# A change to a kernel

A Trainium2 kernel in raw Bass. Each change is traced through the code before it is run; then its result is given, and at the end why.

## The inputs

From the reference program:

~~~python
D_MODEL = 1024
BATCH = 1
SEQ = 1024
DEPTH = 1
DEC_BATCH = 1
DEC_SEQ = 64
PAST_LEN = 512
CHUNK = 64
D_MIX = D_MODEL
D_POOL = D_MIX // 2
D_CONV = D_MIX - D_POOL
POOL_WINDOWS = (2, 4, 8, 16)
N_POOL_GROUPS = len(POOL_WINDOWS)
POOL_GROUP_DIM = D_POOL // N_POOL_GROUPS
POOL_STATE = max(POOL_WINDOWS) - 1
CONV_WIDTH = 31
CONV_STATE = CONV_WIDTH - 1
D_IN = D_POOL + 2 * D_CONV
N_EXPERT_GROUPS = 4
EXPERTS_PER_GROUP = 8
N_EXPERTS = N_EXPERT_GROUPS * EXPERTS_PER_GROUP
TOP_K = 2
D_FF_EXPERT = D_MODEL // 2
MOE_BLOCK = 128
EPS = 1e-6
kernel_name = "hybrid_pool_conformer_hmoe_stream_step"
_drawn_inputs = setup_inputs
def setup_inputs(seed: int = 0) -> dict:
    key = jax.random.key(seed)
    ks = jax.random.split(key, 24)
    f32 = jnp.float32
    nrm = lambda k, shp, s: jax.random.normal(k, shp, f32) * s
    L = DEPTH
    return {
        "x_prompt": nrm(ks[0], (BATCH, SEQ, D_MODEL), 1.0),
        "x_sample": nrm(ks[1], (DEC_BATCH, DEC_SEQ, D_MODEL), 1.0),
        "state_pool": nrm(ks[2], (L, DEC_BATCH, POOL_STATE, D_POOL), 1.0),
        "state_conv": nrm(ks[3], (L, DEC_BATCH, CONV_STATE, D_CONV), 0.5),
        "norm1_g": 1.0 + nrm(ks[4], (L, D_MODEL), 0.02),
        "w_in": nrm(ks[5], (L, D_MODEL, D_IN), D_MODEL ** -0.5),
        "pool_lin": nrm(ks[6], (L, N_POOL_GROUPS, POOL_GROUP_DIM, POOL_GROUP_DIM), POOL_GROUP_DIM ** -0.5),
        "pool_scale": 1.0 + nrm(ks[7], (L, D_POOL), 0.02),
        "conv_dw": nrm(ks[8], (L, CONV_WIDTH, D_CONV), CONV_WIDTH ** -0.5),
        "conv_dw_b": nrm(ks[9], (L, D_CONV), 0.02),
        "conv_ln_g": 1.0 + nrm(ks[10], (L, D_CONV), 0.02),
        "conv_ln_b": nrm(ks[11], (L, D_CONV), 0.02),
        "w_out": nrm(ks[12], (L, D_MIX, D_MODEL), D_MIX ** -0.5),
        "b_out": nrm(ks[13], (L, D_MODEL), 0.02),
        "norm2_g": 1.0 + nrm(ks[14], (L, D_MODEL), 0.02),
        "w_rg": nrm(ks[15], (L, D_MODEL, N_EXPERT_GROUPS), D_MODEL ** -0.5),
        "b_rg": nrm(ks[16], (L, N_EXPERT_GROUPS), 0.01),
        "w_re": nrm(ks[17], (L, N_EXPERT_GROUPS, D_MODEL, EXPERTS_PER_GROUP), D_MODEL ** -0.5),
        "b_re": nrm(ks[18], (L, N_EXPERT_GROUPS, EXPERTS_PER_GROUP), 0.01),
        "w_eg": nrm(ks[19], (L, N_EXPERTS, D_MODEL, D_FF_EXPERT), D_MODEL ** -0.5),
        "w_eu": nrm(ks[20], (L, N_EXPERTS, D_MODEL, D_FF_EXPERT), D_MODEL ** -0.5),
        "w_ed": nrm(ks[21], (L, N_EXPERTS, D_FF_EXPERT, D_MODEL), D_FF_EXPERT ** -0.5),
        "norm_f_g": 1.0 + nrm(ks[22], (D_MODEL,), 0.02),
    }
def setup_inputs(seed=0):
    import zlib
    import numpy as np
    out = dict(_drawn_inputs(seed))
    spreads = {}
    factors = {'conv_ln_g': 13.426,
     'conv_ln_b': 15.115,
     'b_rg': 58.931,
     'b_re': 18.763,
     'norm_f_g': 22.449,
     'pool_scale': 13.129,
     'norm1_g': 2.686,
     'conv_dw_b': 2.741,
     'b_out': 5.922,
     'norm2_g': 6.252}
    for name, (base, spread) in spreads.items():
        noise = np.random.default_rng([zlib.crc32(name.encode()), seed]).standard_normal(out[name].shape)
        drawn = base * np.exp(spread * noise) if base else spread * noise
        out[name] = __import__('jax').numpy.asarray(drawn.astype(out[name].dtype))
    for name, factor in factors.items():
        out[name] = (out[name] * factor).astype(out[name].dtype)
    return out
~~~

## The kernel

This version passes the check below. Parts that the changes do not touch are left out, as marked.

~~~python
from contextlib import ExitStack
import concourse.bass as bass
from concourse import mybir
F32 = mybir.dt.float32
F32R = mybir.dt.float32r
I32 = mybir.dt.int32
U32 = mybir.dt.uint32
ALU = mybir.AluOpType
ACT = mybir.ActivationFunctionType
AX_X = mybir.AxisListType.X
P = 128
BANK = 512
# ... lines 13 to 15 left out
def trunk_kernel(nc, x_prompt, x_sample, state_pool, state_conv, norm1_g, w_in, pool_lin, pool_scale,
# ... lines 17 to 20 left out
    SEQ, D = x_prompt.shape[1], x_prompt.shape[2]
    DEC = x_sample.shape[1]
    KD = D // P
    PS, DPOOL = state_pool.shape[2], state_pool.shape[3]
    CS, DCONV = state_conv.shape[2], state_conv.shape[3]
    TAPS = CS + 1
    NG = pool_lin.shape[1]
    NC = DCONV // P
    GROUPS, PER = w_re.shape[1], w_re.shape[3]
    E = GROUPS * PER
    FF = w_eg.shape[3]
    KF = FF // P
    T = SEQ + DEC
# ... lines 34 to 40 left out
    VW = CS + SEQ + CS + DEC
    HW_ = VW - CS
    UW = PS + SEQ + PS + DEC
# ... lines 44 to 46 left out
    with ctx:
        def sb(name, shape, dt=F32):
            return ctx.enter_context(nc.sbuf_tensor(name, shape, dt))
        def sem(name):
            return ctx.enter_context(nc.semaphore(name))
        hm_dram = nc.dram_tensor("hm_scratch", [T, D], F32).ap()
        x2_dram = nc.dram_tensor("x2_scratch", [T, D], F32).ap()
        y2_dram = nc.dram_tensor("y2_scratch", [2 * T, D], F32).ap()
        big = sb("big", [P, 2 * KD * T], F32R)
        ring = sb("ring", [P, 4 * D], F32R)
        hTr = sb("hTr", [P, 2 * FF], F32R)
        xT_h = big[:, 0:KD * T].rearrange("p (k t) -> p k t", k=KD)
        xT_l = big[:, KD * T:2 * KD * T].rearrange("p (k t) -> p k t", k=KD)
        wo_h = big[:, 0:KD * D].rearrange("p (k n) -> p k n", k=KD)
        wo_l = big[:, KD * D:2 * KD * D].rearrange("p (k n) -> p k n", k=KD)
        HP = 2048
        we_h = [big[:, s * 2 * HP:s * 2 * HP + HP] for s in range(4)]
        we_l = [big[:, s * 2 * HP + HP:(s + 1) * 2 * HP] for s in range(4)]
        part_h = [ring[:, s * 2 * D:s * 2 * D + D].rearrange("p (k n) -> p k n", k=KD) for s in range(2)]
        part_l = [ring[:, s * 2 * D + D:(s + 1) * 2 * D].rearrange("p (k n) -> p k n", k=KD) for s in range(2)]
        hT_h = hTr[:, 0:FF].rearrange("p (k n) -> p k n", k=KF)
        hT_l = hTr[:, FF:2 * FF].rearrange("p (k n) -> p k n", k=KF)
        SZ_V, SZ_U, SZ_H = NC * VW, NG * UW, NC * HW_
        SZ_S1, SZ_S2, SZ_X, SZ_W, SZ_T = 2 * UW, 2112, 2 * D, 3 * D, D
        arena = sb("arena", [P, SZ_V + SZ_U + SZ_H + SZ_S1 + SZ_S2 + SZ_X + SZ_W + SZ_T])
        at = [0]
# ... lines 73 to 80 stand in the diff
        win = [r_s1[:, 0:UW], r_s1[:, UW:2 * UW]]
        ln_sd = [win[1][:, 0:BANK], r_w[:, 0:BANK], r_w[:, BANK:BANK + DEC]]
        hm = [r_s1[:, 0:D], r_s1[:, D:2 * D]]
        junk = r_s2[:, 0:D]
# ... lines 85 to 91 stand in the diff
        prod_t = r_s2[:, D + 2 * NT * E:D + 2 * NT * E + 2 * E].rearrange("p (k e) -> p k e", e=E)
        prod = r_s2[:, 0:2 * NT * E].rearrange("p (s e) -> p s e", e=E)
        assert 2 * T < 4096 and NT == KD + 1 and 2 * KD * (T - D) >= KD * P and SEQ == KD * P
        hots = ([big[:, 2 * KD * D + i * P:2 * KD * D + (i + 1) * P] for i in range(KD)] +
                [hTr[:, i * P:(i + 1) * P] for i in range(KD)] +
                [ring[:, 3 * D + i * P:3 * D + (i + 1) * P] for i in range(2 * NT - 2 * KD)])
        hot_b = ring[:, 2 * D:2 * D + 2 * NT * NBLK].rearrange("p (s b) -> p s b", b=NBLK)
        xt = [r_x[:, 0:D], r_x[:, D:2 * D]]
        xa = (xt + [r_h[:, i * D:(i + 1) * D] for i in range(4)] + [r_u[:, i * D:(i + 1) * D] for i in range(4)])[:NT]
        w_raw = [r_w[:, s * D:(s + 1) * D] for s in range(3)]
# ... lines 102 to 108 stand in the diff
        hid = [r_s2[:, 0:FF], r_s2[:, FF:2 * FF]]
        FB = 7
        x_in = [arena[:, s * D:(s + 1) * D] for s in range(FB)]
        y_in = [arena[:, FB * D + s * 2 * D:FB * D + (s + 1) * 2 * D] for s in range(FB)]
        gf_bc = arena[:, 3 * FB * D:(3 * FB + 1) * D]
        junk_f = arena[:, (3 * FB + 1) * D:(3 * FB + 2) * D]
# ... lines 115 to 118 left out
        iota_i = r_s1[:, BANK:BANK + P].bitcast(I32)
        iota = sb("iota", [P, P])
        grp = sb("grp", [P, E])
        tok_i = r_s1[:, BANK + P:BANK + P + 2 * NT].bitcast(I32)
# ... lines 123 to 125 left out
        NROW = TAPS + 4 + PS + CS
        rows = r_s1[0:NROW, 0:BANK]
        cols = sb("cols", [P, NC, NROW])
        R_B, R_LG, R_LB, R_SC = TAPS, TAPS + 1, TAPS + 2, TAPS + 3
        R_SP, R_SV = TAPS + 4, TAPS + 4 + PS
        plin = sb("plin", [P, NG, P])
# ... lines 132 to 145 left out
        gdif = sb("gdif", [P, NT, GROUPS])
        edif = sb("edif", [P, NT])
        gates = sb("gates", [P, 2, NT])
        gtmp = sb("gtmp", [P, 2, NT])
        pref = sb("pref", [P, NT + 1, E])
        rk_n = sb("rk_n", [P, E])
        cum = [sb("cum0", [P, 16 + E]), sb("cum1", [P, 16 + E])]
# ... lines 153 to 167 left out
        z_ps = [banks(0, 3), banks(3, 3)]
# ... lines 169 to 182 left out
        const_done = sem("const_done")
        rows_in, g1_in, consts_in, rows_tr, cols_done = map(sem, ("rows_in", "g1_in", "consts_in", "rows_tr", "cols_done"))
        xt_in = [sem("xt_in0"), sem("xt_in1")]
        xa_in = [sem(f"xa_in{t}") for t in range(NT)]
        wo_in = [sem(f"wo_in{s}") for s in range(4)]
        w_in_s = [sem(f"w_raw_in{s}") for s in range(3)]
        sum1_done, sd1_done, rs1_done, xs_done, xtr_done, xh_done, xl_done = map(sem, (
            "sum1_done", "sd1_done", "rs1_done", "xs_done", "xtr_done", "xh_done", "xl_done"))
        wh_done, wl_done, z_done, sg_done, v_done, u_done, pad_done = map(sem, (
            "wh_done", "wl_done", "z_done", "sg_done", "v_done", "u_done", "pad_done"))
        conv_step, conv_done, st_tr, st_done, st_out, win_step, d_done, pl_done, yp_done = map(sem, (
            "conv_step", "conv_done", "st_tr", "st_done", "st_out", "win_step", "d_done", "pl_done", "yp_done"))
        mean_done, cen_done, sq_done, var_done, lnsd_done, lnrs_done, nrm_done, mix_done = map(sem, (
            "mean_done", "cen_done", "sq_done", "var_done", "lnsd_done", "lnrs_done", "nrm_done", "mix_done"))
        mh_done, ml_done, out_done, xb_done, x2_done, sum2_done, sd2_done, rs2_done, hm_done = map(sem, (
            "mh_done", "ml_done", "out_done", "xb_done", "x2_done", "sum2_done", "sd2_done", "rs2_done", "hm_done"))
        x2_out = [sem("x2_out0"), sem("x2_out1")]
        hm_out = [sem("hm_out0"), sem("hm_out1")]
        hmtr_done, hmT_done, lg_done, lg_read, rt_step, rt_done, exp_done = map(sem, (
# ... lines 202 to 208 stand in the diff
        xe_tr, xe_high, xe_low, silu_done, act_done, h_tr, h_high, h_low, ye_done, cur_done, zero_done = map(sem, (
            "xe_tr", "xe_high", "xe_low", "silu_done", "act_done", "h_tr", "h_high", "h_low", "ye_done", "cur_done",
            "zero_done"))
        f_x = [sem(f"f_x{s}") for s in range(FB)]
        f_in = [sem(f"f_in{s}") for s in range(FB)]
        gf_in, f_acc, f_sum, f_sd, f_rs, f_y = map(sem, ("gf_in", "f_acc", "f_sum", "f_sd", "f_rs", "f_y"))
# ... lines 215 to 220 stand in the diff
        KINDS = [("gate", 0), ("value", 0), ("gate", 1), ("value", 1), ("gate", 2), ("value", 2), ("pool", 3),
                 ("gate", 3), ("value", 3), ("pool", 2), ("pool", 1), ("pool", 0)]
        CHUNKS = [{"pool": 0, "value": DPOOL, "gate": DPOOL + DCONV}[kind] + c * P for kind, c in KINDS]
# ... lines 224 to 231 stand in the diff
        def hc_at(tok):
            return tok if tok < SEQ else tok + CS
# ... lines 234 to 239 stand in the diff
            return (low_pool if n in POOL_PIECES else low_dve), len(mine), mine.index(n) + 1
        def wait_low(eng, j, n):
            s, per, k = low_count(n % NP)
            eng.wait_ge(s, j * per + (per if n >= 0 else 0) + k)
# ... lines 244 to 255 left out
        def _(sp):
# ... lines 257 to 263 left out
            for src in (conv_dw[0], conv_dw_b, conv_ln_g, conv_ln_b, pool_scale, state_pool[0, 0], state_conv[0, 0]):
                n = src.shape[0]
                sp.dma_start(rows[r0:r0 + n, :], src).then_inc(rows_in, 16)
                r0 += n
            def load_w_in(j):
                if j >= 3:
                    sp.wait_ge(wl_done, j - 2)
                src = w_in[0, :, CHUNKS[j]:CHUNKS[j] + P].rearrange("(k p) n -> p k n", p=P)
                sp.dma_start(w_raw[j % 3].rearrange("p (k n) -> p k n", k=KD), src).then_inc(w_in_s[j % 3], 16)
# ... lines 273 to 304 left out
            for s in range(4):
                sp.wait_ge(st_done, s + 1)
                sp.dma_start(dst[s], states[0:(CS if s < 2 else PS), s, :]).then_inc(st_out, 16)
# ... lines 308 to 310 left out
            sp.wait_ge(help_done, TAPS)
# ... lines 312 to 325 left out
            def weights(j, overflow):
                if overflow:
                    e = [sp.value_load(eob[0:1, bass.ds(2 * j + b - E, 1)], min_val=0, max_val=E - 1) for b in (0, 1)]
                else:
                    e = [2 * j, 2 * j + 1]
# ... lines 331 to 338 stand in the diff
            for s in range(2):
                sp.wait_ge(x2_out[s], 16 * len(range(s, NT, 2)))
# ... lines 341 to 361 left out
            sp.wait_ge(st_out, 64)
# ... lines 363 to 365 left out
        def _(act):
            act.sem_inc(high_done, NP)
            act.sem_inc(silu_done, 2)
            act.sem_inc(ye_done, 2)
            def w_high(j):
# ... lines 371 to 373 left out
                act.activation(part_h[j % 2], w_raw[j % 3].rearrange("p (k n) -> p k n", k=KD), ACT.Copy).then_inc(wh_done, 1)
            def wo_high(k):
                act.wait_ge(wo_in[k % 4], 16 * (k // 4 + 1))
                act.wait_ge(z_done, NCH)
                act.activation(wo_h[:, k, :], wo_raw[k % 4], ACT.Copy).then_inc(wh_done, 1)
            def x_high(t):
                act.wait_ge(xtr_done, t + 1)
                act.activation(xT_h[:, :, t * P:t * P + ROWS[t]], xa_ps[t % 2][:, :, 0:ROWS[t]],
                               ACT.Copy).then_inc(xh_done, 1)
            act.wait_ge(const_done, 1)
            for t in range(NT):
# ... lines 385 to 391 left out
                act.activation(stat[0:r, 1, t:t + 1], stat[0:r, 0, t:t + 1], ACT.Sqrt, bias=eps[0:r, :],
                               scale=1.0 / D).then_inc(sd1_done, 1)
                if t >= 2:
                    x_high(t - 2)
                if t == 3:
                    act.wait_ge(rows_tr, 1)
                    act.activation(cols[:, :, :], cols_ps, ACT.Copy).then_inc(cols_done, 1)
# ... lines 399 to 402 left out
            def gate(c):
                act.wait_ge(z_done, J["gate", c] + 1)
                if c:
                    act.wait_ge(v_done, c)
                act.activation(sg, z_ps[J["gate", c] % 2][:, 0:T], ACT.Sigmoid).then_inc(sg_done, 1)
            def pool_in(g):
                j = J["pool", g]
                act.wait_ge(z_done, j + 1)
                z = z_ps[j % 2]
                act.activation(u_ext[:, g, PS:PS + SEQ], z[:, 0:SEQ], ACT.Copy)
# ... lines 413 to 433 stand in the diff
                src = win[g % 2][:, PS:UW]
                act.activation(src, src, ACT.Copy, scale=1.0 / (2 << g)).then_inc(scaled_done, 1)
            def state_rows(s):
                n = CS if s < 2 else PS
                act.wait_ge(st_tr, s + 1)
                act.activation(states[0:n, s, :], st_ps[s % 2][0:n, :], ACT.Copy).then_inc(st_done, 1)
            def pooled(i):
                g = POOL_ORDER[i]
                act.wait_ge(pl_done, i + 1)
                act.activation(u_ext[:, g, 0:T], z_ps[i % 2][:, 0:T], ACT.Copy,
                               scale=cols[:, g, R_SC:R_SC + 1]).then_inc(yp_done, 1)
            def ln_square(n):
                tok, w = BLOCKS[n]
                act.wait_ge(cen_done, n + 1)
# ... lines 448 to 454 stand in the diff
                act.wait_ge(var_done, n + 1)
                if n == 0:
                    act.wait_ge(d_done, NG - 1)
                act.activation(ln_sd[n], var_ps[n][:, 0:w], ACT.Sqrt, bias=eps[:, :]).then_inc(lnsd_done, 1)
            act.wait_ge(pad_done, 1)
# ... lines 460 to 465 stand in the diff
                    pool_in(c)
                if j + 2 < NCH:
# ... lines 468 to 474 stand in the diff
                    window_scale(2)
                    act.wait_ge(v_done, NC)
                    state_rows(0)
# ... lines 478 to 494 stand in the diff
                for c in range(NC):
# ... lines 496 to 505 stand in the diff
                act.wait_ge(mix_done, NC * (min(tok // BANK, 2) + 1))
                if t >= 2:
                    act.wait_ge(out_done, t - 1)
                act.activation(part_h[t % 2][:, 0:NG, 0:r], u_ext[:, :, tok:tok + r], ACT.Copy)
                act.activation(part_h[t % 2][:, NG:KD, 0:r], hc[:, :, hc_at(tok):hc_at(tok) + r],
                               ACT.Copy).then_inc(mh_done, 1)
            def hm_turned(t):
                act.wait_ge(hmtr_done, t + 1)
                if t:
                    act.wait_ge(lg_done, t)
                act.activation(hmT[:, :, 0:ROWS[t]], x_ps[:, :, 0:ROWS[t]], ACT.Copy).then_inc(hmT_done, 1)
# ... lines 517 to 522 stand in the diff
                if t:
                    act.wait_ge(sum2_done, t)
                if t in (0, 2):
# ... lines 526 to 529 left out
                act.activation(stat[0:r, 4, t:t + 1], stat[0:r, 3, t:t + 1], ACT.Sqrt, bias=eps[0:r, :],
                               scale=1.0 / D).then_inc(sd2_done, 1)
# ... lines 532 to 535 left out
                if t == 2:
                    ln_deviation(1)
                    ln_deviation(2)
# ... lines 539 to 545 left out
            hm_turned(NT - 1)
            act.wait_ge(rt_done, NT)
# ... lines 548 to 556 stand in the diff
            def silu(j, b):
                act.wait_ge(piece_used, NP * (j + 1) + (2, 6)[b])
                act.wait_ge(h_tr, 2 * j + 1 + b)
                act.activation(act_t[b], gate_ps, ACT.Silu).then_inc(silu_done, 1)
            def result(j, b):
                act.wait_ge(piece_used, NP * j + (NP + 8, NP)[b])
                act.wait_ge(scat[b], 16 * (j + 1))
                act.activation(ye[b], ye_ps, ACT.Copy).then_inc(ye_done, 1)
# ... lines 565 to 583 left out
            for t in range(NT):
# ... lines 585 to 591 left out
                act.activation(stat[0:r, 1, t:t + 1], stat[0:r, 0, t:t + 1], ACT.Sqrt, bias=eps[0:r, :],
                               scale=1.0 / D).then_inc(f_sd, 1)
        @block.tensor
        def _(pe):
# ... lines 596 to 647 left out
            for j in range(1, NCH):
                pe.wait_ge(wl_done, j + 1)
                if j >= 2:
# ... lines 651 to 653 left out
                    elif kind == "value":
                        pe.wait_ge(v_done, c + 1)
                    else:
                        pe.wait_ge(u_done, POOL_ORDER.index(c) + 1)
# ... lines 658 to 662 left out
                        ln_mean(0)
                if j == 9:
# ... lines 665 to 671 stand in the diff
                pe.wait_ge(d_done, i + 1)
                if i >= 2:
                    pe.wait_ge(yp_done, i - 1)
                for n, (tok, w) in enumerate(BLOCKS):
                    off = PS + tok if tok < SEQ else PS + tok + PS
                    ins = pe.matmul(z_ps[i % 2][:, tok:tok + w], plin[:, g, :], u_ext[:, g, off:off + w],
                                    start=True, stop=True)
                ins.then_inc(pl_done, 1)
            def ln_variance(n):
                w = BLOCKS[n][1]
                pe.wait_ge(sq_done, n + 1)
                for c in range(NC):
# ... lines 684 to 689 stand in the diff
            pe.wait_ge(lnsd_done, 1)
            turn_state(2)
            turn_state(3)
            pool_lin_product(2)
            pool_lin_product(3)
            pe.wait_ge(yp_done, NG)
            def out_proj(t):
                r = ROWS[t]
                pe.wait_ge(ml_done, t + 1)
                if t == 0:
                    pe.wait_ge(wl_done, NCH + len(POOL_WO))
# ... lines 701 to 703 left out
                for half in range(2):
                    c0 = half * BANK
                    ins = product(out_ps[t % 2][0:r, c0:c0 + BANK],
                                  [(part_h[t % 2][:, k, 0:r], part_l[t % 2][:, k, 0:r], wo_h[:, k, c0:c0 + BANK],
                                    wo_l[:, k, c0:c0 + BANK]) for k in range(KD)], True)
# ... lines 709 to 729 left out
            def ranks(t):
# ... lines 731 to 736 left out
                ins = pe.matmul(rk_ps[:, t, :], ones[:, :], pref[:, t, :], start=False, stop=True)
                if t == NT - 1:
                    ins = pe.matmul(rk_ps[:, NT, :], ones[:, :], pref[:, NT, :], start=True, stop=True)
                ins.then_inc(rk_done, 1)
            for t in range(NT + 3):
                if t < NT:
                    out_proj(t)
                elif t == NT:
# ... lines 745 to 751 stand in the diff
                    pe.wait_ge(cen_done, 3)
                    ln_variance(1)
# ... lines 754 to 773 left out
            def expert_in(j, n, out):
                b, _, half = PIECES[n]
# ... lines 776 to 784 left out
            def expert_out(j, n):
                b, _, half = PIECES[n]
# ... lines 787 to 833 left out
        def _(dve):
            n_dve = NP - len(POOL_PIECES)
# ... lines 836 to 841 stand in the diff
                dve.wait_ge(sd1_done, t + 1)
                dve.reciprocal(stat[0:r, 2, t:t + 1], stat[0:r, 1, t:t + 1]).then_inc(rs1_done, 1)
                dve.wait_ge(rs1_done, t + 1)
                dve.scalar_tensor_tensor(xa[t][0:r, :], xa[t][0:r, :], stat[0:r, 2, t:t + 1], g1_bc[0:r, :],
                                         ALU.mult, ALU.mult).then_inc(xs_done, 1)
            def x_low(t):
                r, tok = ROWS[t], t * P
                dve.wait_ge(xh_done, t + 1)
                dve.tensor_tensor(xT_l[:, :, tok:tok + r], xa_ps[t % 2][:, :, 0:r], xT_h[:, :, tok:tok + r].bitcast(F32),
                                  ALU.subtract).then_inc(xl_done, 1)
# ... lines 852 to 859 left out
            def glu(c):
                z = z_ps[J["value", c] % 2]
                dve.wait_ge(sg_done, c + 1)
                dve.wait_ge(z_done, J["value", c] + 1)
                dve.tensor_tensor(v_ext[:, c, CS:CS + SEQ], z[:, 0:SEQ], sg[:, 0:SEQ], ALU.mult).then_inc(conv_step, 1)
                dve.tensor_tensor(v_ext[:, c, CS + SEQ + CS:VW], z[:, SEQ:T], sg[:, SEQ:T],
                                  ALU.mult).then_inc(v_done, 1)
                steps[0] += 1
                dve.wait_ge(v_done, c + 1)
                dve.wait_ge(conv_step, steps[0])
            def taps(n, *parts):
                for _ in range(n):
                    for part, c in parts:
                        a, b = PART[part]
                        j = at_tap.get((part, c), 0)
                        if j:
                            dve.wait_ge(conv_step, last[part, c])
                            dve.scalar_tensor_tensor(hc[:, c, a:b], v_ext[:, c, a + j:b + j], cols[:, c, j:j + 1],
                                                     hc[:, c, a:b], ALU.mult, ALU.add).then_inc(conv_step, 1)
                        else:
                            dve.tensor_scalar(hc[:, c, a:b], v_ext[:, c, a:b], cols[:, c, 0:1],
                                              cols[:, c, R_B:R_B + 1], ALU.mult, ALU.add).then_inc(conv_step, 1)
                        steps[0] += 1
                        at_tap[part, c], last[part, c] = j + 1, steps[0]
# ... lines 884 to 886 left out
            taps(21, ("A", 0), ("B", 0))
            glu(1)
            taps(TAPS - 21, ("A", 0), ("B", 0))
            taps(10, ("A", 1))
            glu(2)
            taps(TAPS - 10, ("A", 1), ("A", 2))
            taps(10, ("A", 2), ("B", 2))
            glu(3)
            taps(TAPS, ("A", 3))
            dve.wait_ge(conv_step, steps[0])
            dve.engine_nop().then_inc(conv_done, 1)
            def ln_center(n):
                tok, w = BLOCKS[n]
                y = hc[:, :, hc_at(tok):hc_at(tok) + w]
                dve.wait_ge(mean_done, n + 1)
                dve.tensor_tensor(y, y, mean_ps[n][:, 0:w].unsqueeze(1).to_broadcast([P, NC, w]),
                                  ALU.subtract).then_inc(cen_done, 1)
            def ln_normal(n):
                tok, w = BLOCKS[n]
                y = hc[:, :, hc_at(tok):hc_at(tok) + w]
# ... lines 907 to 909 left out
                dve.wait_ge(cen_done, n + 1)
                dve.tensor_tensor(y, y, ln_sd[n].unsqueeze(1).to_broadcast([P, NC, w]), ALU.mult).then_inc(nrm_done, 1)
# ... lines 912 to 929 stand in the diff
                dve.tensor_tensor(part_l[t % 2][:, 0:NG, 0:r], u_ext[:, :, tok:tok + r],
                                  part_h[t % 2][:, 0:NG, 0:r].bitcast(F32), ALU.subtract)
                dve.tensor_tensor(part_l[t % 2][:, NG:KD, 0:r], hc[:, :, hc_at(tok):hc_at(tok) + r],
                                  part_h[t % 2][:, NG:KD, 0:r].bitcast(F32), ALU.subtract).then_inc(ml_done, 1)
            def residual(t):
# ... lines 935 to 937 left out
                dve.tensor_tensor(xt[t % 2][0:r, :], out_ps[t % 2][0:r, :], xt[t % 2][0:r, :],
                                  ALU.add).then_inc(x2_done, 1)
            def hm_row(t):
# ... lines 941 to 947 left out
                dve.scalar_tensor_tensor(hm[t % 2][0:r, :].rearrange("p (k q) -> p q k", k=KD),
                                         xt[t % 2][0:r, :].rearrange("p (q k) -> p q k", k=KD), stat[0:r, 5, t:t + 1],
                                         g2_bc[0:r, :].rearrange("p (q k) -> p q k", k=KD),
                                         ALU.mult, ALU.mult).then_inc(hm_done, 1)
            done = [0]
            def step(ins):
                done[0] += 1
                ins.then_inc(rt_step, 1)
                dve.wait_ge(rt_step, done[0])
# ... lines 957 to 976 left out
            def count(t):
                step(dve.tensor_tensor(Mx[:, 2 * t:2 * t + 2, :], iota[:, 0:E].unsqueeze(1).to_broadcast([P, 2, E]),
                                       eid[:, t, :].unsqueeze(2).to_broadcast([P, 2, E]), ALU.is_equal))
                step(dve.tensor_tensor(MS[:, t, :], Mx[:, 2 * t, :], Mx[:, 2 * t + 1, :], ALU.add))
                dve.tensor_tensor(pref[:, t + 1, :], pref[:, t, :], MS[:, t, :], ALU.add).then_inc(counted, 1)
                dve.wait_ge(counted, t + 1)
            def place(t):
# ... lines 984 to 987 left out
                step(dve.tensor_tensor(prod_t, Mx[:, a:b, :], rk_ps[:, t, :].unsqueeze(1).to_broadcast([P, 2, E]),
                                       ALU.mult))
                dve.engine_nop().then_inc(placed, 1)
                step(dve.tensor_reduce(s_r[:, a:b], prod_t, AX_X, ALU.add))
# ... lines 992 to 997 left out
                dve.tensor_scalar(s_w[:, a:b], slots_e[:, a:b], -1.0, float(E - 1), ALU.mult, ALU.add)
                dve.tensor_tensor(s_q[:, a:b], s_q[:, a:b], slots_e[:, a:b], ALU.add)
                if t == NT - 1:
                    dve.wait_ge(out_done, NT - 1)
                for s in (a, b - 1):
                    ins = dve.tensor_scalar(hots[s], iota[:, :], lane[:, s:s + 1], tokv[:, s:s + 1], ALU.is_equal,
                                            ALU.mult)
# ... lines 1005 to 1019 stand in the diff
                if t < NT:
                    residual(t)
                    hm_row(t)
# ... lines 1023 to 1031 left out
                if 2 <= t < NT + 2:
                    route(t - 2)
                    count(t - 2)
# ... lines 1035 to 1037 left out
            for m in range(2, -(-T // P)):
                step(dve.scalar_tensor_tensor(nb[:, :], rk_n[:, :], float(m * P), nb[:, :], ALU.is_gt, ALU.add))
            step(dve.tensor_copy(cum[0][:, 16:16 + E], nb[:, :]))
            for i, s in enumerate((1, 2, 4, 8, 16)):
                src, dst = cum[i % 2], cum[(i + 1) % 2]
                step(dve.tensor_tensor(dst[:, 16:16 + E], src[:, 16:16 + E], src[:, 16 - s:16 - s + E], ALU.add))
# ... lines 1044 to 1054 left out
            step(dve.tensor_scalar(idx_f[:, 1, :], ix_ps, 0.0, FAR, ALU.is_equal, ALU.mult))
            step(dve.scalar_tensor_tensor(idx_f[:, 0, :], ix_ps, -1.0, idx_f[:, 1, :], ALU.add, ALU.add))
# ... lines 1057 to 1061 left out
            step(dve.tensor_reduce(eob_f[:, 0:OVERFLOW], cmp_[:, :, :], AX_X, ALU.add))
# ... lines 1063 to 1065 left out
            step(dve.tensor_reduce(eob_f[:, OVERFLOW:OVERFLOW + 1], cmp_[:, 0, 0:OVERFLOW // 2], AX_X, ALU.add))
            step(dve.tensor_scalar(eob_f[:, OVERFLOW:OVERFLOW + 1], eob_f[:, OVERFLOW:OVERFLOW + 1], float(PAIRS), None,
                                   ALU.add))
            dve.tensor_copy(eob[:, 0:OVERFLOW + 1], eob_f[:, 0:OVERFLOW + 1]).then_inc(plan_done, 1)
            dve.wait_ge(exp_done, 2)
            step(dve.tensor_reduce(gtmp[:, 0, :], gdif[:, :, :], AX_X, ALU.add))
            step(dve.tensor_scalar(gtmp[:, 1, :], edif[:, :], 1.0, None, ALU.add))
            step(dve.tensor_tensor(gtmp[:, 0, :], gtmp[:, 0, :], gtmp[:, 1, :], ALU.mult))
            step(dve.reciprocal(gates[:, 0, :], gtmp[:, 0, :]))
# ... lines 1075 to 1081 stand in the diff
            def hidden(j, b):
                dve.wait_ge(silu_done, 2 * j + 3 + b)
                dve.wait_ge(piece_used, NP * (j + 1) + (4, 10)[b])
                dve.tensor_tensor(hid[b].rearrange("p (k q) -> p q k", k=KF),
                                  act_t[b].rearrange("p (q k) -> p q k", k=KF),
                                  up_ps.rearrange("p (q k) -> p q k", k=KF), ALU.mult).then_inc(act_done, 1)
            def hidden_parts(j, b):
                dve.wait_ge(h_tr, 2 * j + 3 + b)
                dve.wait_ge(piece_used, NP * j + (12, 20)[b])
                dve.tensor_copy(hT_h, h_ps).then_inc(h_high, 1)
                dve.wait_ge(h_high, 2 * j + 1 + b)
                dve.tensor_tensor(hT_l, h_ps, hT_h.bitcast(F32), ALU.subtract).then_inc(h_low, 1)
# ... lines 1094 to 1110 left out
            def combine(t):
# ... lines 1112 to 1114 left out
                for k in range(2):
                    dve.scalar_tensor_tensor(x_in[s][0:r, :], y_in[s][0:r, k * D:(k + 1) * D], gates[0:r, k, t:t + 1],
                                             x_in[s][0:r, :], ALU.mult, ALU.add).then_inc(f_acc, 1)
                    dve.wait_ge(f_acc, 2 * t + k + 1)
            def final(t):
# ... lines 1120 to 1123 left out
                dve.scalar_tensor_tensor(x_in[s][0:r, :], x_in[s][0:r, :], stat[0:r, 2, t:t + 1], gf_bc[0:r, :],
                                         ALU.mult, ALU.mult).then_inc(f_y, 1)
# ... lines 1126 to 1133 left out
        def _(pool):
            done = [0]
            def step(ins):
                done[0] += 1
                ins.then_inc(zero_done, 1)
                pool.wait_ge(zero_done, done[0])
# ... lines 1140 to 1161 left out
            def w_low(j):
                pool.wait_ge(wh_done, j + 1)
                pool.tensor_tensor(part_l[j % 2], w_raw[j % 3].rearrange("p (k n) -> p k n", k=KD),
                                   part_h[j % 2].bitcast(F32), ALU.subtract).then_inc(wl_done, 1)
            def wo_low(k):
                pool.wait_ge(wh_done, NCH + k + 1)
                pool.tensor_tensor(wo_l[:, k, :], wo_raw[k % 4], wo_h[:, k, :].bitcast(F32),
                                   ALU.subtract).then_inc(wl_done, 1)
# ... lines 1170 to 1173 left out
            for c in range(NC):
# ... lines 1175 to 1177 left out
                step(pool.tensor_copy(u_ext[:, c, PS + SEQ:PS + SEQ + PS], cols[:, c, R_SP:R_SP + PS]))
# ... lines 1179 to 1184 left out
            def windows(g):
                i, w = POOL_ORDER.index(g), 2 << g
                pool.wait_ge(u_done, i + 1)
                src, lo = u_ext[:, g, :], 0
                for d in range(g + 1):
                    s = 1 << d
                    lo += s
                    win_op(pool.tensor_tensor(win[d % 2][:, lo:UW], src[:, lo:UW], src[:, lo - s:UW - s], ALU.add))
                    src = win[d % 2]
                win_op(pool.tensor_tensor(fix[:, g, 0:w - 1], src[:, PS:PS + w - 1], inv_cnt[:, 0:w - 1], ALU.mult))
                win_op(pool.tensor_tensor(fix[:, g, 0:w - 1], fix[:, g, 0:w - 1], u_ext[:, g, PS:PS + w - 1],
                                          ALU.subtract))
                pool.sem_inc(win_done, 1)
            def difference(g):
                i, w = POOL_ORDER.index(g), 2 << g
                pool.wait_ge(scaled_done, i + 1)
# ... lines 1201 to 1222 stand in the diff
                    difference(3)
                if step_j == 10:
                    windows(2)
# ... lines 1226 to 1233 stand in the diff
            wo_low(POOL_WO[2])
            pool.wait_ge(consts_in, 16 * (6 + GROUPS))
            uses = [len(range(s, NT, 2)) for s in range(2)]
            for t in range(NT):
# ... lines 1238 to 1243 stand in the diff
                pool.wait_ge(x2_out[s], 16 * uses[s])
            pool.memset(xe[0], 0.0)
# ... lines 1246 to 1249 left out
            last_token, last_row = pool.to_reg(T - 1), pool.to_reg(2 * T - 1)
# ... lines 1251 to 1261 left out
            pool.wait_ge(idx_done, 1)
            gather(0, g_idx)
# ... lines 1264 to 1270 stand in the diff
                pool.tensor_copy(cur[:, b:b + 1], g_idx[:, bass.ds(2 * j + 2 + b, 1)]).then_inc(cur_done, 1)
                pool.wait_ge(cur_done, 4 * j + (1, 3)[b])
# ... lines 1273 to 1309 left out
    sp, sc = inputs["state_pool"].shape, inputs["state_conv"].shape
# ... lines 1311 to 1317 left out
~~~

## The check

Each version is built for the chip and then run in the instruction-level simulator with its race detector on. The run must end, and the outputs must be finite and agree with the reference within bounds. A version can fail by a data race, a semaphore race, a deadlock, NaN or inf, wrong values, a read of memory that it has not written, or a refusal by the build. The simulator fills memory that was never written with NaN and refuses most reads of bytes that still belong to an earlier tile. The race detector takes semaphore waits and drains, with what follows from them, as order. Queue order serves between TensorE's matmuls and transposes, except in the row-tile case below; on another engine it does not order a compute instruction's write after an earlier compute instruction's read, whatever the distance. It also counts as data races, when nothing orders them, two engines on one PSUM bank and 32-partition quadrant, reads included; two matmuls from different row tiles of one tiling mode into one bank and quadrant; and two Pool instructions in which different Q7 cores both read or both write the same 16 partitions, the cores being counted from each operand's start partition. A wait on an engine's compute instruction covers its earlier compute instructions. Most reads of SBUF or PSUM bytes last written under another tensor's name are refused, padding included.

## Change 1, to the kernel above

~~~diff
--- before.py
+++ after.py
@@ -73,8 +73,8 @@
         def region(size):
             at[0] += size
             return arena[:, at[0] - size:at[0]]
-        r_v, r_u, r_h = region(SZ_V), region(SZ_U), region(SZ_H)
-        r_s1, r_s2, r_x, r_w, r_t = region(SZ_S1), region(SZ_S2), region(SZ_X), region(SZ_W), region(SZ_T)
+        r_v, r_u, r_h, r_w = region(SZ_V), region(SZ_U), region(SZ_H), region(SZ_W)
+        r_s1, r_s2, r_x, r_t = region(SZ_S1), region(SZ_S2), region(SZ_X), region(SZ_T)
         v_ext = r_v.rearrange("p (c t) -> p c t", c=NC)
         u_ext = r_u.rearrange("p (g t) -> p g t", g=NG)
         hc = r_h.rearrange("p (c t) -> p c t", c=NC)
@@ -85,7 +85,7 @@
         sg = r_s2[:, D:D + T]
         sq = [r[:, 0:NC * BANK].rearrange("p (c t) -> p c t", c=NC) for r in (r_x, r_s2)] + [
             r_w[:, D:D + NC * DEC].rearrange("p (c t) -> p c t", c=NC)]
-        taps_pr = [r_x[:, s * D:s * D + HW_ - BANK] for s in range(2)]
+        taps_pr = [[r[:, s * D:s * D + HW_ - BANK] for s in range(2)] for r in (r_x, r_s2)]
         states = r_s2[:, 0:4 * BANK].rearrange("p (s n) -> p s n", s=4)
         Mx = r_s2[:, D:D + 2 * NT * E].rearrange("p (s e) -> p s e", e=E)
         MS = sb("MS", [P, NT, E])
@@ -102,7 +102,7 @@
         wo_raw = w_raw + [r_t]
         g1_bc = r_t
         hmT = r_t.rearrange("p (k n) -> p k n", k=KD)
-        raw = [arena[:, s * HP:(s + 1) * HP] for s in range(6)]
+        raw = [arena[:, s * HP:(s + 1) * HP] for s in range(8)]
         xe = xt
         ye = [r_s1[:, 0:D], r_s1[:, D:2 * D]]
         act_t = [r_t[:, 0:FF], r_t[:, FF:2 * FF]]
@@ -202,7 +202,7 @@
             "hmtr_done", "hmT_done", "lg_done", "lg_read", "rt_step", "rt_done", "exp_done"))
         counted, rk_done, hot_done, ix_done, plan_done, idx_done = map(sem, (
             "counted", "rk_done", "hot_done", "ix_done", "plan_done", "idx_done"))
-        raw_in = [sem(f"raw_in{s}") for s in range(6)]
+        raw_in = [sem(f"raw_in{s}") for s in range(8)]
         high_done, low_dve, low_pool, piece_used = map(sem, ("high_done", "low_dve", "low_pool", "piece_used"))
         gath = [sem("gath0"), sem("gath1")]
         scat = [sem("scat0"), sem("scat1")]
@@ -215,6 +215,7 @@
         f_out = [sem(f"f_out{s}") for s in range(FB)]
         prod_done, help_done, win_done, scaled_done, wl_dve = map(sem, (
             "prod_done", "help_done", "win_done", "scaled_done", "wl_dve"))
+        zeros_set = sem("zeros_set")
         sc_all, cur_seen, placed = sem("scattered"), sem("cur_seen"), sem("placed")
         def x_rows(t):
             return x_prompt[0, t * P:(t + 1) * P, :] if t * P < SEQ else x_sample[0, :, :]
@@ -224,8 +225,9 @@
         NCH = len(CHUNKS)
         POOL_ORDER = [c for kind, c in KINDS if kind == "pool"]
         J = {kc: j for j, kc in enumerate(KINDS)}
-        PART = {"A": (0, BANK), "B": (BANK, HW_)}
-        HELPED = 1
+        CUT = HW_ - 220
+        PART = {"A": (0, BANK), "B": (BANK, HW_), "C": (BANK, CUT)}
+        HELPED = [(1, BANK, HW_), (3, CUT, HW_)]
         help_n = {4: 7, 5: 7, 6: 7, 8: 6, 9: TAPS - 1 - 27}
         DVE_WO = (0, 1, 4, 5, 6)
         POOL_WO = [k for k in range(KD) if k not in DVE_WO]
@@ -234,6 +236,11 @@
         PIECES = [(0, "g", 0), (0, "g", 1), (0, "u", 0), (0, "u", 1), (1, "g", 0), (1, "g", 1),
                   (0, "d", 0), (0, "d", 1), (1, "u", 0), (1, "u", 1), (1, "d", 0), (1, "d", 1)]
         NP = len(PIECES)
+        assert 8 * HP <= SZ_V + SZ_U + SZ_H + SZ_W
+        RAW = [n if n in (0, 1, 6, 7) else n % 6 for n in range(NP)]
+        def raw_count(j, n):
+            shared = RAW.count(RAW[n])
+            return 16 * shared * j + 16 * (RAW[:n + 1].count(RAW[n]))
         POOL_PIECES = (5, 11)
         def low_count(n):
             mine = [m for m in range(NP) if (m in POOL_PIECES) == (n in POOL_PIECES)]
@@ -331,8 +338,8 @@
                 for n, (b, m, half) in enumerate(PIECES):
                     w = {"g": w_eg, "u": w_eu, "d": w_ed}[m]
                     src = w[0, bass.ds(e[b], 1), :, :].rearrange("a (p k) n -> p (a k n)", p=P)
-                    wait_low(sp, j, n - 6)
-                    sp.dma_start(raw[n % 6], src[:, half * HP:(half + 1) * HP]).then_inc(raw_in[n % 6], 16)
+                    wait_low(sp, j, n - NP // RAW.count(RAW[n]))
+                    sp.dma_start(raw[RAW[n]], src[:, half * HP:(half + 1) * HP]).then_inc(raw_in[RAW[n]], 16)
             n_pairs = pair_loop(sp, weights)
             wait_low(sp, n_pairs - 1, NP - 2)
             wait_low(sp, n_pairs - 1, NP - 1)
@@ -413,21 +420,22 @@
                 act.activation(u_end[:, g, 0, :], z[:, SEQ - PS:SEQ], ACT.Copy)
                 act.activation(u_end[:, g, 1, :], z[:, T - PS:T], ACT.Copy)
                 act.activation(u_ext[:, g, PS + SEQ + PS:UW], z[:, SEQ:T], ACT.Copy).then_inc(u_done, 1)
-            made = [0]
-            def products(n):
-                a, b = PART["B"]
-                for j in range(made[0], made[0] + n):
-                    scale = cols[:, HELPED, j:j + 1]
+            made = [0, 0]
+            def products(h, n):
+                c, a, b = HELPED[h]
+                if made[h] == 0:
+                    act.wait_ge(v_done, c + 1)
+                for j in range(made[h], made[h] + n):
+                    scale = cols[:, c, j:j + 1]
                     if j == 0:
-                        act.wait_ge(v_done, HELPED + 1)
-                        act.activation(hc[:, HELPED, a:b], v_ext[:, HELPED, a:b], ACT.Identity, scale=scale,
-                                       bias=cols[:, HELPED, R_B:R_B + 1]).then_inc(prod_done, 1)
+                        act.activation(hc[:, c, a:b], v_ext[:, c, a:b], ACT.Identity, scale=scale,
+                                       bias=cols[:, c, R_B:R_B + 1]).then_inc(prod_done, 1)
                     else:
                         if j >= 3:
-                            act.wait_ge(help_done, j - 1)
-                        act.activation(taps_pr[j % 2], v_ext[:, HELPED, a + j:b + j], ACT.Copy,
+                            act.wait_ge(help_done, h * TAPS + j - 1)
+                        act.activation(taps_pr[h][j % 2][:, 0:b - a], v_ext[:, c, a + j:b + j], ACT.Copy,
                                        scale=scale).then_inc(prod_done, 1)
-                made[0] += n
+                made[h] += n
             def window_scale(g):
                 i = POOL_ORDER.index(g)
                 act.wait_ge(win_done, i + 1)
@@ -448,7 +456,7 @@
                 if n == 0:
                     act.wait_ge(help_done, TAPS)
                 if n == 1:
-                    act.wait_ge(st_out, 64)
+                    act.wait_ge(help_done, 2 * TAPS)
                 act.activation(sq[n][:, :, 0:w], hc[:, :, hc_at(tok):hc_at(tok) + w], ACT.Square).then_inc(sq_done, 1)
             def ln_deviation(n):
                 tok, w = BLOCKS[n]
@@ -460,6 +468,7 @@
             for j, (kind, c) in enumerate(KINDS):
                 if j == NCH - 1:
                     ln_square(0)
+                    window_scale(1)
                 if kind == "gate":
                     gate(c)
                 elif kind == "pool":
@@ -468,7 +477,7 @@
                     w_high(j + 2)
                 step_j = j + 1
                 if step_j in help_n:
-                    products(help_n[step_j] + (made[0] == 0))
+                    products(0, help_n[step_j] + (made[0] == 0))
                 if step_j == 8:
                     window_scale(3)
                 if step_j == 11:
@@ -478,17 +487,18 @@
                     state_rows(1)
             wo_high(0)
             wo_high(1)
-            window_scale(1)
+            ln_deviation(0)
             wo_high(2)
             wo_high(3)
-            ln_deviation(0)
             window_scale(0)
             pooled(0)
             wo_high(4)
             wo_high(5)
             pooled(1)
             state_rows(2)
+            wo_high(6)
             state_rows(3)
+            wo_high(7)
             def ln_swish(n):
                 tok, w = BLOCKS[n]
                 act.wait_ge(nrm_done, n + 1)
@@ -496,10 +506,8 @@
                     y = hc[:, c, hc_at(tok):hc_at(tok) + w]
                     act.activation(y, y, ACT.Silu, scale=cols[:, c, R_LG:R_LG + 1],
                                    bias=cols[:, c, R_LB:R_LB + 1]).then_inc(mix_done, 1)
+            pooled(2)
             ln_swish(0)
-            wo_high(6)
-            wo_high(7)
-            pooled(2)
             pooled(3)
             def mix_high(t):
                 r, tok = ROWS[t], t * P
@@ -517,6 +525,8 @@
             act.wait_ge(yp_done, NG)
             mix_high(0)
             mix_high(1)
+            act.wait_ge(st_out, 64)
+            products(1, TAPS)
             for t in range(NT):
                 r = ROWS[t]
                 act.wait_ge(x2_done, t + 1)
@@ -548,9 +558,9 @@
             act.activation(gdif[:, :, :], gdif[:, :, :], ACT.Exp).then_inc(exp_done, 1)
             act.activation(edif[:, :], edif[:, :], ACT.Exp).then_inc(exp_done, 1)
             def high(j, n):
-                act.wait_ge(raw_in[n % 6], 32 * j + 16 * (n // 6 + 1))
+                act.wait_ge(raw_in[RAW[n]], raw_count(j, n))
                 act.wait_ge(piece_used, NP * j + n + 1 + (NP - 4))
-                act.activation(we_h[n % 4], raw[n % 6], ACT.Copy).then_inc(high_done, 1)
+                act.activation(we_h[n % 4], raw[RAW[n]], ACT.Copy).then_inc(high_done, 1)
             def rows_high(j, b):
                 act.wait_ge(xe_tr, 2 * j + 1 + b)
                 act.activation(part_h[b], xe_ps, ACT.Copy).then_inc(xe_high, 1)
@@ -665,7 +675,6 @@
                     pe.wait_ge(v_done, NC)
                     turn_state(0)
                     turn_state(1)
-            pe.wait_ge(u_done, NG)
             pe.wait_ge(consts_in, 16 * (6 + GROUPS))
             def pool_lin_product(i):
                 g = POOL_ORDER[i]
@@ -684,6 +693,7 @@
                     ins = pe.matmul(var_ps[n][:, 0:w], mean_w[:, :], sq[n][:, c, 0:w], start=(c == 0), stop=(c == NC - 1))
                 ins.then_inc(var_done, 1)
             ln_variance(0)
+            pe.wait_ge(u_done, NG)
             pool_lin_product(0)
             pool_lin_product(1)
             pe.wait_ge(cen_done, 1)
@@ -745,7 +755,7 @@
                     pe.sem_inc(piece_used, NP)
                 if t == 1:
                     pe.wait_ge(conv_done, 2)
-                    pe.wait_ge(help_done, TAPS)
+                    pe.wait_ge(help_done, 2 * TAPS)
                     ln_mean(1)
                     ln_mean(2)
                 if t == 2:
@@ -836,6 +846,12 @@
             dve.sem_inc(low_dve, n_dve)
             dve.sem_inc(act_done, 2)
             dve.sem_inc(h_low, 2)
+            dve.memset(pref[:, 0, :], 0.0)
+            dve.memset(cum[0][:, :], 0.0)
+            dve.memset(cum[1][:, :], 0.0)
+            dve.memset(gdif[:, :, :], 0.0)
+            dve.memset(edif[:, :], 0.0).then_inc(zeros_set, 1)
+            dve.wait_ge(zeros_set, 1)
             dve.wait_ge(g1_in, 16)
             def x_scaled(t):
                 r = ROWS[t]
@@ -912,18 +928,18 @@
             def wo_low(k):
                 dve.wait_ge(wh_done, NCH + k + 1)
                 dve.tensor_tensor(wo_l[:, k, :], wo_raw[k % 4], wo_h[:, k, :].bitcast(F32), ALU.subtract).then_inc(wl_dve, 1)
-            taps(2, ("B", 2), ("B", 3))
+            taps(2, ("B", 2), ("C", 3))
             ln_center(0)
-            taps(4, ("B", 2), ("B", 3))
+            taps(4, ("B", 2), ("C", 3))
             wo_low(0)
             wo_low(1)
-            taps(2, ("B", 2), ("B", 3))
+            taps(2, ("B", 2), ("C", 3))
             ln_normal(0)
             wo_low(4)
             wo_low(5)
-            taps(1, ("B", 2), ("B", 3))
+            taps(1, ("B", 2), ("C", 3))
             wo_low(6)
-            taps(1, ("B", 2), ("B", 3))
+            taps(1, ("B", 2), ("C", 3))
             def mix_low(t):
                 r, tok = ROWS[t], t * P
                 dve.wait_ge(mh_done, t + 1)
@@ -1005,15 +1021,10 @@
                 step(ins)
             dve.wait_ge(consts_in, 16 * (6 + GROUPS))
             dve.wait_ge(const_done, 1)
-            step(dve.memset(pref[:, 0, :], 0.0))
-            step(dve.memset(cum[0][:, :], 0.0))
-            step(dve.memset(cum[1][:, :], 0.0))
-            step(dve.memset(gdif[:, :, :], 0.0))
-            step(dve.memset(edif[:, :], 0.0))
             mix_low(0)
             mix_low(1)
-            taps(TAPS - 10 - 10, ("B", 2), ("B", 3))
-            taps(TAPS - (TAPS - 10), ("B", 3))
+            taps(TAPS - 10 - 10, ("B", 2), ("C", 3))
+            taps(TAPS - (TAPS - 10), ("C", 3))
             dve.wait_ge(conv_step, steps[0])
             dve.engine_nop().then_inc(conv_done, 1)
             for t in range(NT + 3):
@@ -1075,7 +1086,7 @@
             step(dve.tensor_tensor(gates[:, 1, :], gates[:, 0, :], edif[:, :], ALU.mult))
             def low(j, n):
                 dve.wait_ge(high_done, NP * (j + 1) + n + 1)
-                dve.tensor_tensor(we_l[n % 4], raw[n % 6], we_h[n % 4].bitcast(F32), ALU.subtract).then_inc(low_dve, 1)
+                dve.tensor_tensor(we_l[n % 4], raw[RAW[n]], we_h[n % 4].bitcast(F32), ALU.subtract).then_inc(low_dve, 1)
             def rows_low(j, b):
                 dve.wait_ge(xe_high, 2 * j + 1 + b)
                 dve.tensor_tensor(part_l[b], xe_ps, part_h[b].bitcast(F32), ALU.subtract).then_inc(xe_low, 1)
@@ -1201,22 +1212,23 @@
                 win_op(pool.tensor_tensor(u_ext[:, g, PS:UW], win[g % 2][:, PS:UW], u_ext[:, g, PS:UW], ALU.subtract))
                 pool.tensor_copy(u_ext[:, g, PS:PS + w - 1], fix[:, g, 0:w - 1]).then_inc(d_done, 1)
                 pool.wait_ge(d_done, i + 1)
-            added = [0]
-            def additions(n):
-                a, b = PART["B"]
-                if added[0] == 0:
-                    pool.wait_ge(prod_done, 1)
+            added = [0, 0]
+            def additions(h, n):
+                c, a, b = HELPED[h]
+                if added[h] == 0:
+                    pool.wait_ge(prod_done, h * TAPS + 1)
                     pool.sem_inc(help_done, 1)
-                for j in range(added[0] + 1, added[0] + n + 1):
-                    pool.wait_ge(prod_done, j + 1)
-                    pool.wait_ge(help_done, j)
-                    pool.tensor_tensor(hc[:, HELPED, a:b], hc[:, HELPED, a:b], taps_pr[j % 2], ALU.add).then_inc(help_done, 1)
-                added[0] += n
+                for j in range(added[h] + 1, added[h] + n + 1):
+                    pool.wait_ge(prod_done, h * TAPS + j + 1)
+                    pool.wait_ge(help_done, h * TAPS + j)
+                    pool.tensor_tensor(hc[:, c, a:b], hc[:, c, a:b], taps_pr[h][j % 2][:, 0:b - a],
+                                       ALU.add).then_inc(help_done, 1)
+                added[h] += n
             for step_j in range(1, NCH):
                 if step_j + 1 < NCH:
                     w_low(step_j + 1)
                 if step_j in help_n:
-                    additions(help_n[step_j])
+                    additions(0, help_n[step_j])
                 if step_j == 7:
                     windows(3)
                 if step_j == 8:
@@ -1226,8 +1238,8 @@
                 if step_j == 11:
                     difference(2)
                     windows(1)
+            difference(1)
             windows(0)
-            difference(1)
             wo_low(POOL_WO[0])
             wo_low(POOL_WO[1])
             difference(0)
@@ -1238,6 +1250,8 @@
                 r = ROWS[t]
                 pool.wait_ge(xt_in[t % 2], 16 * (t // 2 + 1))
                 pool.tensor_tensor(xt[t % 2][0:r, :], xt[t % 2][0:r, :], bo_bc[0:r, :], ALU.add).then_inc(xb_done, 1)
+                if t == 1:
+                    additions(1, TAPS - 1)
             pool.sem_inc(low_pool, len(POOL_PIECES))
             for s in range(2):
                 pool.wait_ge(hm_out[s], 16 * uses[s])
@@ -1264,7 +1278,7 @@
             gather(1, g_idx)
             def low(j, n):
                 pool.wait_ge(high_done, NP * (j + 1) + n + 1)
-                pool.tensor_tensor(we_l[n % 4], raw[n % 6], we_h[n % 4].bitcast(F32), ALU.subtract).then_inc(low_pool, 1)
+                pool.tensor_tensor(we_l[n % 4], raw[RAW[n]], we_h[n % 4].bitcast(F32), ALU.subtract).then_inc(low_pool, 1)
             def next_rows(j, b):
                 pool.wait_ge(xe_tr, 2 * j + 1 + b)
                 pool.wait_ge(idx_done, 1)
~~~

### Trace

1. Hunks in order.
 - Regions: `r_w` moves to follow `r_h`; s1, s2, x, t shift.
 - `taps_pr` becomes two pairs, in `r_x` and `r_s2`.
 - `raw` and `raw_in` go from 6 to 8; `zeros_set` is added.
 - `CUT`, part "C" and a two-entry `HELPED` appear; `RAW` and `raw_count` index the weight slots.
 - SP weight loads take new waits.
 - ACT `products(h, n)`; `ln_square(1)` waits `help_done` instead of `st_out`; `window_scale(1)`, `ln_deviation(0)`, `wo_high(6/7)` and `pooled(2)` move; `products(1, TAPS)` is inserted before the x2 loop; `high` is reindexed.
 - PE: the `u_done` wait moves after `ln_variance(0)`; `ln_mean(1)` waits `2 * TAPS`.
 - DVE: five memsets move to the start; taps use "C"; `low` is reindexed.
 - Pool: `additions(h, n)`; `difference(1)` goes before `windows(0)`; `additions(1, TAPS - 1)` runs after the xb of t = 1; `low` is reindexed.

2. Space. VW = 1148, HW_ = UW = 1118, so SZ_V = 4592 and SZ_U = SZ_H = 4472, with SZ_W = 3072. The sum is 16608, and `8 * HP` is 16384, so the new assert holds. The arena total of 24028 elements is unchanged. Bases are now w 13536, s1 16608, s2 18844, x 20956, t 23004.

3. Weight slots. RAW = [0,1,2,3,4,5,6,7,2,3,4,5]. Piece 0 waits 16j+16, piece 2 waits 32j+16, piece 8 waits 32j+32, which match the loads per slot. SP waits on n-12 for single slots (piece 0 at j=0: `low_dve` >= 1, against a seed of 10) and n-6 for shared ones (piece 2 waits piece 8 of the pair before). The counts close.

4. First use of `raw[6]` and `raw[7]`, at 12288 to 16384, over the end of `r_h` and most of `r_w`. Earlier users of `r_w` are `w_raw`, `ln_sd[1]`, `ln_sd[2]` and `sq[2]`, all needed before the last mix. SP's guard before the first pair is in left-out lines.

5. Memsets. `pref`, `cum`, `gdif`, `edif` are tensors of their own. The last memset increments `zeros_set`, and DVE waits for it, which covers the earlier ones. `step` counts from its own `done`, so fewer steps stay consistent. Closed.

6. Window order. POOL_ORDER is 3,2,1,0. ACT runs `window_scale(2)` at step 11, then at j=11 `ln_square(0)` and `window_scale(1)`, which waits `win_done` 3. Pool gives that after `difference(2)` (scaled 2) and `windows(1)` (u_done 3, from `pool_in(1)` at j=10). Neither needs `pool_in(0)`, so no cycle. `windows(0)` writes only `win[0]`, while `ln_sd[0]` is in `win[1]` and waits d_done 3. Closed.

7. `wo_high(6)` needs slot 2 free, by Pool's `wo_low(2)`, and that needs only `wo_high(2)`. `wo_high(7)` needs `wo_low(3)`. `pooled(2)` needs pl_done 3, whose PE waits are d_done 3 and yp_done 1. No cycle is found.

8. PE `ln_variance(0)` now precedes the `u_done` wait. `z_ps` uses banks 0 to 5. The bank of `var_ps[0]` is in left-out lines, so this stays unsettled.

9. Tap counts for h=1. The first helper ends at help_done = 31. The seed makes 32; addition j waits 31+j and leaves 32+j; the last, j=30, leaves 62 = 2·TAPS. Product j waits 31+j-1, so addition j-2 has finished with that slot. prod_done waits are 31+j+1. The handshake between products and additions is right. The v_ext read ends at 1118+30 = 1148, in bounds. DVE "C" stops at CUT = 898 and the helper starts there.

10. Who else uses `taps_pr[1]`? It occupies `r_s2[:, 0:220]` and `r_s2[:, 1024:1244]`. `states` is covered by the inserted `act.wait_ge(st_out, 64)`, `sg` by `v_done`, and `sq[1]` by the `help_done` wait of 62. There remains `junk = r_s2[:, 0:D]`, elements 0 to 1023, over slot 0.

11. Is `junk` written while slot 0 is live? Directly after `products(1, TAPS)` ACT enters the x2 loop: at t=0 it waits `x2_done` 1, then the lines `if t in (0, 2):` and `stat[0:r, 4, ...]` surround left-out lines that form the row's square sum. The own-engine wait `sum2_done` for t>0 fits one shared scratch, and `junk` is a printed one of that shape.

12. Run t=0. Product 30 (slot 0) waits help_done 60, so addition 29 is done, and addition 30 still has to read `r_s2[:, 0:220]`. ACT goes on once `x2_done` is 1. That comes from DVE `residual(0)`, fed by `out_proj(0)` and by xb(0). Pool does xb(0) before `additions(1, ...)`, under `if t == 1`. PE waits `2 * TAPS` only after `out_proj(1)`. So no printed order ties addition 30 before the square of row 0. The only ACT wait on 62 is in `ln_square(1)`, which cannot come first: it needs ln_mean(1), and DVE's centering comes after `hm_row(0)`, printed straight after `residual(0)` in the loop and needing row 0's deviation. The left-out line under `if t in (0, 2):` is untouched by the diff, and no threshold of 62 existed before it. A Pool read against an ACT write on the same bytes is thus unordered.

13. A second consequence of moving `r_w`. `gf_bc` is fixed at 21504 to 22528. Formerly that was in `r_w` (19932 to 23004), idle during the experts; now it is in `r_x`, that is `xe[0]` and `xe[1]`. If SP loads it on the old waits alone, it may overlap the gathers' rows. The load is in left-out lines, so this is only a possible fault, of the same class. The Trainium skill's DMA page says that the ordering available between DMAs is the completion semaphore, so queue position would not help.

14. Weighing. Slot counts, tap counts and the moved memsets hold, and no deadlock appears. The first weak point is `taps_pr[1][0]` under ACT's row-square scratch at t=0, racing Pool's last addition; next comes `gf_bc` in `r_x`. Both are data races. What tempers this is that the scratch's actual use in that loop is not printed. The forecast is a data race between ACT and Pool.

Verdict before the run: it fails with a data race (chance of passing: 33 in 100).

### Result

The version failed with a data race.

~~~text
RaceCondition: Single-core race (core 0)
WRITE(arena) without proper synchronization with prior op READ(arena) which is Pool instruction #158, but this WRITE is only synchronized with Pool instructions through #156.
Prior Instruction I-5267 :  PL TensorTensor wait:S[help_done]>=61 out=[dt.float32@arena_set+13316:[[24028, 128], [1, 220]]] in=[dt.float32@arena_set+13316:[[24028, 128], [1, 220]], dt.float32@arena_set+18844:[[24028, 128], [1, 220]]] op=AluOpType.add  update:S[help_done]++1
Current Instruction I-767 : ACT Activation wait:S[var_done]>=1 out=[dt.float32@arena_set+18844:[[24028, 128], [1, 1024]], dt.float32@stat_set+27:[[54, 128], [1, 1]]] in=[dt.float32@arena_set+20956:[[24028, 128], [1, 1024]], 0, 1, 0] func=ActivationFunctionType.Square  update:S[sum2_done]++1
Prior Instruction Traceback:
  File
~~~

## Trying a fix

Steps 11 and 12 found this fault. Pool #158 (wait 61) is addition 30, at 18844; the `Square` of width 1024 is row 0's. Product 30's wait of 60 reaches only #156, addition 28. ACT needs `help_done` 62 before the loop.

~~~diff
--- before.py
+++ after.py
@@ -528,4 +528,5 @@
             act.wait_ge(st_out, 64)
             products(1, TAPS)
+            act.wait_ge(help_done, 2 * TAPS)
             for t in range(NT):
                 r = ROWS[t]
~~~

The wait for 62 covers Pool's last addition, so the square of row 0 can overwrite slot 0. Later scratch in `r_s2` likely follows through ACT's row sums. Pool reaches 62 from products issued before the wait and from `xb` of rows 0 and 1, so no cycle is visible. What remains is `gf_bc`, now over `xe`: its load is not printed, and a race there could have been hidden. Chance of passing: 72 in 100.

The patched version passed the check.

The pass confirms the cause: with the wait for `2 * TAPS` the square of row 0 follows Pool's last addition. The patch cures the race; it gives up overlap of ACT's row loop with the last two additions, where slots off `junk` would not. No race over `gf_bc` was reported, though its load is left out and the remark on later scratch guessed. The patched version was not run on a chip.

## Why change 1 failed

The rule comes from the check: another engine's write must be ordered after the earlier read by a wait, direct or through a chain of waits. The producer's loop of this two-slot handoff never waits for its last two reads. Before the change the one helper's slots lay in `r_x`, off `junk`, and ACT waited for `help_done` TAPS before `ln_square(0)`. A result on a chip can be harmed: the Trainium skill's overview calls unsynchronised access by independent engines a real hazard, and squares could enter the convolution sum.

The trace in hindsight. The forecast was right, by the true cause; steps 10 to 12 decided it. Step 12 is false in "so addition 29 is done": `help_done` 60 is left by addition 28, as step 9's own formula gives. Step 7 is false in "whose PE waits are d_done 3 and yp_done 1": `pe.wait_ge(lnsd_done, 1)` also stands before that product. It is false too in "needs only `wo_high(2)`": Pool issues `difference(1)` and `windows(0)`, with their waits on `scaled_done` 3 and `u_done` 4, before that `wo_low`. Step 1 is false in "s1, s2, x, t shift": `r_t` begins at 23004 both before and after the change. Step 6's "writes only `win[0]`" leaves out `fix`, which `windows(0)` also writes. Step 10's "There remains `junk`" leaves out `Mx` (from element 1024, over slot 1), and `prod` and `hid[0]` (both from element 0, over slot 0); the message names none of them, and the patched version passes with those overlaps still there.

Step 11 guessed `junk` for the square, and the message confirms it. Step 12's centering order rested partly on left-out lines. The doubts of step 4 (`raw[6]`, `raw[7]`), step 8 (`var_ps[0]`) and step 13 (`gf_bc` now in `r_x`) concern places that the patch leaves alone, and the patched version passed with them as they were.

To carry over. When a two-slot handoff between engines is given new scratch, check every later write to those bytes, by any engine: the handoff's last wait leaves the final reads uncovered (here additions 29 and 30), so a later scratch write such as `junk` must be ordered after them, by its own wait or by an order that already covers them, or use other bytes.
